# A change to a kernel

A Trainium2 kernel in Tile. Each change is traced through the code before it is run; then its result is given, and at the end why.

## The inputs

From the reference program:

~~~python
D_MODEL = 2048
BATCH = 1
SEQ = 256
DEPTH = 1
GLA_HEADS = 4
GLA_DK = D_MODEL // 8
GLA_DV = D_MODEL // 4
GLA_KEY_W = GLA_HEADS * GLA_DK
GLA_VAL_W = GLA_HEADS * GLA_DV
GLA_GATE_RANK = 16
GLA_GATE_TAU = 16.0
GLA_CHUNK = 64
CONV_CH = D_MODEL
CONV_WIDTH = 31
FFN_HIDDEN = (8 * D_MODEL + 3 * 256 - 1) // (3 * 256) * 256
RMS_EPS = 1e-6
LN_EPS = 1e-5
IN_SPLITS = (GLA_KEY_W, GLA_KEY_W, GLA_VAL_W, GLA_VAL_W, GLA_GATE_RANK, 2 * CONV_CH, 2 * D_MODEL)
IN_W = sum(IN_SPLITS)
kernel_name = 'hybrid_gla_conformer_conv_gated_merge'
_drawn_inputs = setup_inputs
def setup_inputs(seed: int = 0) -> dict:
    key = jax.random.key(seed)
    ks = jax.random.split(key, 19)
    L = DEPTH
    def nrm(k, shape, scale):
        return jax.random.normal(k, shape, jnp.float32) * scale
    return {
        'x': nrm(ks[0], (BATCH, SEQ, D_MODEL), 1.0),
        'norm_mix': 1.0 + nrm(ks[1], (L, D_MODEL), 0.02),
        'w_in': nrm(ks[2], (L, D_MODEL, IN_W), D_MODEL ** -0.5),
        'w_alpha2': nrm(ks[3], (L, GLA_GATE_RANK, GLA_KEY_W), GLA_GATE_RANK ** -0.5),
        'b_alpha2': nrm(ks[4], (L, GLA_KEY_W), 0.02),
        'gla_norm': 1.0 + nrm(ks[5], (L, GLA_VAL_W), 0.02),
        'w_o_gla': nrm(ks[6], (L, GLA_VAL_W, D_MODEL), GLA_VAL_W ** -0.5),
        'conv_w': nrm(ks[7], (L, CONV_WIDTH, CONV_CH), CONV_WIDTH ** -0.5),
        'conv_b': nrm(ks[8], (L, CONV_CH), 0.02),
        'conv_norm_g': 1.0 + nrm(ks[9], (L, CONV_CH), 0.02),
        'conv_norm_b': nrm(ks[10], (L, CONV_CH), 0.02),
        'w_pw2': nrm(ks[11], (L, CONV_CH, D_MODEL), CONV_CH ** -0.5),
        'b_pw2': nrm(ks[12], (L, D_MODEL), 0.02),
        'w_out': nrm(ks[13], (L, D_MODEL, D_MODEL), D_MODEL ** -0.5),
        'norm_ffn': 1.0 + nrm(ks[14], (L, D_MODEL), 0.02),
        'w_gate': nrm(ks[15], (L, D_MODEL, FFN_HIDDEN), D_MODEL ** -0.5),
        'w_up': nrm(ks[16], (L, D_MODEL, FFN_HIDDEN), D_MODEL ** -0.5),
        'w_down': nrm(ks[17], (L, FFN_HIDDEN, D_MODEL), FFN_HIDDEN ** -0.5),
        'norm_final': 1.0 + nrm(ks[18], (D_MODEL,), 0.02),
    }
def setup_inputs(seed=0):
    import zlib
    import numpy as np
    out = dict(_drawn_inputs(seed))
    spreads = {}
    factors = {'norm_mix': 3.376,
     'b_alpha2': 8.0,
     'gla_norm': 8.0,
     'conv_b': 16.455,
     'conv_norm_g': 56.408,
     'conv_norm_b': 62.876,
     'b_pw2': 42.136,
     'norm_ffn': 11.474,
     'norm_final': 8.073}
    for name, (base, spread) in spreads.items():
        noise = np.random.default_rng([zlib.crc32(name.encode()), seed]).standard_normal(out[name].shape)
        drawn = base * np.exp(spread * noise) if base else spread * noise
        out[name] = __import__('jax').numpy.asarray(drawn.astype(out[name].dtype))
    for name, factor in factors.items():
        out[name] = (out[name] * factor).astype(out[name].dtype)
    return out
~~~

## The kernel

This version passes the check below.

~~~python
from contextlib import ExitStack, nullcontext
from collections import deque
import concourse.bass as bass
from concourse import mybir
from concourse.masks import make_identity
from concourse._compat import with_exitstack
F32 = mybir.dt.float32
F32R = mybir.dt.float32r
AF = mybir.ActivationFunctionType
ALU = mybir.AluOpType
P = 128
T = 256
D = 2048
KT = D // P
HID = 5632
HT = HID // P
CW = 31
H = 4
NB = 512
Q0, K0, V0, R0, A0, U0, G0, GA0, GB0 = 0, 1024, 2048, 4096, 6144, 6160, 8208, 10256, 12304
P_MIX, P_CB, P_LG, P_LB, P_PB, P_GN, P_NF, P_BA = [i * 16 for i in range(8)]
LOOK = 4
RAW = 3
NA = 60
NS = 8
WARM = 10
BUD, BG, BO = 1.22, 0.95, 1.05
@with_exitstack
def trunk(ctx: ExitStack, tc, xT, par, convw, ws, wal2, nfin, out):
    nc = tc.nc
    cpool = ctx.enter_context(tc.tile_pool(name="cpool", bufs=1))
    apool = ctx.enter_context(tc.tile_pool(name="apool", bufs=NA))
    tpool = ctx.enter_context(tc.tile_pool(name="tpool", bufs=8))
    wpool = ctx.enter_context(tc.tile_pool(name="wpool", bufs=LOOK + 1))
    pacc = ctx.enter_context(tc.tile_pool(name="pacc", bufs=8, space=bass.MemoryType.PSUM))
    uid = [0]
    def nm(s):
        uid[0] += 1
        return f"{s}_{uid[0]}"
    def atile(shape, dt=F32, s="a"):
        return apool.tile(shape, dt, tag="a", name=nm(s))
    def ttile(s="t"):
        return tpool.tile([P, T], F32, tag="t", name=nm(s))
    def misc(shape=(P, 512)):
        return pacc.tile(list(shape), F32, tag="acc", name=nm("m"))
    v, sc, pe = nc.vector, nc.scalar, nc.tensor
    pr = cpool.tile([P, 8 * 16], F32, tag="pr", name="pr")
    nc.scalar.dma_start(pr, par)
    ones = cpool.tile([P, P], F32, tag="ones", name="ones")
    v.memset(ones, 1.0 / D)
    onesh = cpool.tile([P, P], F32, tag="onesh", name="onesh")
    v.memset(onesh, 1.0 / 512)
    eps6 = cpool.tile([P, 1], F32, tag="eps6", name="eps6")
    v.memset(eps6, 1e-6)
    eps5 = cpool.tile([P, 1], F32, tag="eps5", name="eps5")
    v.memset(eps5, 1e-5)
    ident = cpool.tile([P, P], F32, tag="ident", name="ident")
    make_identity(nc, ident)
    warm = misc()
    for i in range(WARM):
        pe.matmul(warm[:, 0:P], lhsT=ones, rhs=ones, start=True, stop=True)
    cw = cpool.tile([P, KT, CW], F32, tag="cw", name="cw")
    wa = []
    alr = cpool.tile([16, T], F32, tag="alr", name="alr")
    rstd = cpool.tile([P, T], F32, tag="rstd", name="rstd")
    dummy = cpool.tile([P, 1], F32, tag="dummy", name="dummy")
    ss = cpool.tile([P, 2, 5], F32, tag="ss", name="ss")
    def pcol(off, i):
        return pr[:, off + i:off + i + 1]
    def split(dst, src):
        sc.copy(dst[:, 0:T], src)
        v.tensor_tensor(dst[:, T:2 * T], src, dst[:, 0:T].bitcast(F32), op=ALU.subtract)
    tick = [0]
    order = {}
    done = set()
    class Work:
        def __init__(self):
            self.steps, self.last = deque(), 0
        def add(self, cost, fn, delay=0):
            self.steps.append((cost, fn, delay))
        def mark(self, name):
            self.add(0.0, lambda: done.add(name))
        def ready(self):
            return self.steps and self.last + self.steps[0][2] <= tick[0]
        def step(self):
            cost, fn, _ = self.steps.popleft()
            with ExitStack() as es:
                for e in "vp":
                    if e in order:
                        es.enter_context(tc.issue_after(order[e]))
                fn()
            self.last = tick[0]
            return cost
        def drain(self, name):
            while name not in done:
                self.step()
    conv_w_, gla_w_ = Work(), Work()
    credit = [0.0]
    def pump(amount):
        tick[0] += 1
        credit[0] = min(credit[0] + amount, 3.0)
        while credit[0] > 0 and (gla_w_.ready() or conv_w_.ready()):
            q = gla_w_ if gla_w_.ready() else conv_w_
            credit[0] -= q.step()
    blocks = []
    def add_block(width, nk, form, xs, evac, before=None, budget=BUD):
        blocks.append(dict(width=width, nk=nk, form=form, xs=xs, evac=evac,
                           before=before, budget=budget))
    loads = []
    staged = {}
    nload = [0]
    raws = {}
    def load_next():
        i = nload[0]
        if i >= len(loads):
            return
        nload[0] += 1
        g, e, n, k, kp, width = loads[i]
        first = i < len(blocks[0]["chunks"])
        if 0 < i and first:
            x_load(k, kp)
        if first or e == 0:
            size = n if first else 2 * n
            raw = (atile([P, NB], s="raw") if kp == 1 else
                   wpool.tile([P, 4 * NB], F32, tag="raw", name=nm("raw"), bufs=RAW))
            with tc.issue_after(order["s"]) if "s" in order else nullcontext():
                d = nc.sync.dma_start(raw[:, 0:size], ws[g, :, e:e + size])
            raws["t"] = raw
            if i == 0:
                order["s"] = d.ins
        r0 = 0 if first else e
        r = raws["t"][:, r0:r0 + n]
        if i == 0:
            x_load(k, kp)
        hi, lo = (wpool.tile([P, kp, width], F32R, tag=t, name=nm(t)) for t in ("hi", "lo"))
        fl = lambda t: t.rearrange("p k n -> p (k n)")
        order["a"] = sc.copy(fl(hi), r).ins
        gs = [x_gain(j) for j in range(k, k + kp)] if first else []
        order["v"] = v.tensor_tensor(fl(lo), r, fl(hi).bitcast(F32), op=ALU.subtract).ins
        for x in gs:
            XU.append(atile([P, 2 * T], F32R, "xu"))
            with tc.issue_after(order["a"]), tc.issue_after(order["v"]):
                split(XU[-1], x)
        staged[i] = (hi, lo)
    def run_blocks():
        group = 0
        for b in blocks:
            b["first"] = len(loads)
            kp = 2 * NB // b["width"]
            b["chunks"] = [(k, kp) for k in range(0, b["nk"], kp)]
            if b is blocks[0]:
                b["chunks"] = [(k, 1) for k in range(NS)] + b["chunks"][NS // 2:]
            for k, kp in b["chunks"]:
                at = k * b["width"]
                loads.append((group + at // (4 * NB), at % (4 * NB), kp * b["width"], k, kp, b["width"]))
            group += b["nk"] * b["width"] // (4 * NB)
        for b in blocks:
            if b["before"]:
                b["before"]()
            nch = len(b["chunks"])
            nt = b["width"] // P if b["form"] != "A" else 2
            acc = {}
            def part(c, n):
                hi, lo = staged[b["first"] + c]
                if c == 0:
                    acc[n] = pacc.tile([P, NB], F32, tag="acc", name=nm("acc"))
                a = acc[n]
                k0, kp = b["chunks"][c]
                for kk in range(kp):
                    k = k0 + kk
                    st, en = k == 0, k == b["nk"] - 1
                    x = b["xs"]()[k]
                    xh, xl = x[:, 0:T], x[:, T:2 * T]
                    if b["form"] == "A":
                        t = slice(n * P, (n + 1) * P)
                        pe.matmul(a, lhsT=xh[:, t], rhs=hi[:, kk, :], start=st, stop=False)
                        pe.matmul(a, lhsT=xh[:, t], rhs=lo[:, kk, :], start=False, stop=False)
                        last = pe.matmul(a, lhsT=xl[:, t], rhs=hi[:, kk, :], start=False, stop=en)
                    else:
                        wh = hi[:, kk, n * P:(n + 1) * P]
                        wl = lo[:, kk, n * P:(n + 1) * P]
                        if b["form"] == "M":
                            pe.matmul(a, lhsT=wh, rhs=x, start=st, stop=False)
                            last = pe.matmul(a[:, T:2 * T], lhsT=wl, rhs=xh, start=False, stop=en)
                        else:
                            a1 = a[:, 0:T]
                            pe.matmul(a1, lhsT=wh, rhs=xh, start=st, stop=False)
                            pe.matmul(a1, lhsT=wh, rhs=xl, start=False, stop=False)
                            last = pe.matmul(a1, lhsT=wl, rhs=xh, start=False, stop=en)
                order["p"] = last.ins
                if c == nch - 1:
                    b["evac"](n, acc.pop(n))
            group = LOOK if b is blocks[-1] else 1
            cs = list(range(nch))
            while cs:
                now = cs[:1] if len(cs) > group else cs
                cs = cs[len(now):]
                while nload[0] < len(loads) and nload[0] <= b["first"] + now[0] + LOOK:
                    load_next()
                for n in range(nt):
                    for c in now:
                        part(c, n)
                for c in now:
                    del staged[b["first"] + c]
                    pump(b["budget"])
    def merged_sum(a, bias=None):
        t1 = ttile("ms")
        if bias is None:
            sc.copy(t1, a[:, 0:T])
        else:
            sc.activation(t1, a[:, 0:T], AF.Identity, bias=bias)
        t2 = ttile("mt")
        v.tensor_tensor(t2, a[:, T:2 * T], t1, op=ALU.add)
        return t2
    def rms_bcast(dst, acc_t, mat, eps):
        m = misc()
        pe.matmul(m[:, 0:T], lhsT=mat, rhs=acc_t, start=True, stop=True)
        s = ttile("rs")
        sc.activation(s, m[:, 0:T], AF.Sqrt, bias=eps)
        v.reciprocal(dst, s)
    xp = []
    XU = []
    X = []
    ssum = []
    def x_load(k0, kp):
        if k0 % 2 == 0:
            xp.append(atile([P, 2, T], s="x"))
        with tc.issue_after(order["s"]):
            d = nc.sync.dma_start(xp[-1][:, k0 % 2:k0 % 2 + kp, :], xT[:, k0:k0 + kp, :])
        order["s"] = d.ins
    def x_gain(k):
        g = ttile("xg")
        v.tensor_scalar(g, xp[k // 2][:, k % 2, :], pcol(P_MIX, k), None, op0=ALU.mult)
        return g
    def x_sq(i):
        def f():
            q = atile([P, 2, T], s="sq")
            sc.activation(q, xp[i], AF.Square)
            if ssum:
                o = atile([P, 2, T], s="ssum")
                v.tensor_tensor(o, ssum[-1], q, op=ALU.add)
                ssum.append(o)
            else:
                ssum.append(q)
        return f
    def x_fold():
        f = ttile("sf")
        v.tensor_tensor(f, ssum[-1][:, 0, :], ssum[-1][:, 1, :], op=ALU.add)
        ssum.append(f)
    def x_norm():
        for i in range(8):
            conv_w_.add(0.6, x_sq(i))
        conv_w_.add(0.4, x_fold)
        conv_w_.add(1.7, lambda: rms_bcast(rstd, ssum[-1], ones, eps6), 1)
        conv_w_.mark("rstd")
        with tc.issue_after(order["s"]):
            nc.sync.dma_start(cw, convw)
        for i in range(2):
            wa.append(atile([16, NB], s="wa"))
            nc.sync.dma_start(wa[i], wal2[:, i * NB:(i + 1) * NB])
        for k in range(KT):
            conv_w_.add(0.7, x_scaled(k))
        conv_w_.mark("x")
    def x_scaled(k):
        def f():
            s = atile([P, 2 * T], F32R, "xs")
            t = ttile("xn")
            v.scalar_tensor_tensor(t, in0=xp[k // 2][:, k % 2, :], scalar=pcol(P_MIX, k), in1=rstd,
                                   op0=ALU.mult, op1=ALU.mult)
            split(s, t)
            X.append(s)
        return f
    U = {}
    YC = {}
    US = {}
    def u_tile(i):
        if i // 2 not in U:
            U[i // 2] = atile([P, 2, T], s="u")
        return U[i // 2][:, i % 2, :]
    NU = 2
    def val_evac(blk):
        def f(n, a):
            u = u_tile(4 * blk + n)
            sc.copy(u, a[:, 0:T])
            v.tensor_tensor(u, a[:, T:2 * T], u, op=ALU.add)
        return f
    def gate_evac(blk):
        def f(n, a):
            i = 4 * blk + n
            if blk == 0 and n == 0:
                conv_w_.drain("rstd")
            t = merged_sum(a)
            s = ttile("sg")
            if blk < NU:
                v.tensor_tensor(s, t, rstd, op=ALU.mult)
                sc.activation(s, s, AF.Sigmoid)
                v.tensor_tensor(s, s, rstd, op=ALU.mult)
            else:
                sc.activation(s, t, AF.Sigmoid)
            v.tensor_tensor(u_tile(i), u_tile(i), s, op=ALU.mult)
            if n % 2:
                conv(i // 2)
        return f
    def conv(p):
        def first(j):
            def f():
                if j == 0:
                    YC[p] = atile([P, 2, T], s="yc")
                i = 2 * p + j
                sc.activation(YC[p][:, j, :], u_tile(i), AF.Identity,
                              scale=cw[:, i, CW - 1:CW], bias=pcol(P_CB, i))
            return f
        def tap(d, j):
            def f():
                i = 2 * p + j
                y = YC[p][:, j, :]
                v.scalar_tensor_tensor(y[:, d:T], in0=u_tile(i)[:, 0:T - d],
                                       scalar=cw[:, i, CW - 1 - d:CW - d], in1=y[:, d:T],
                                       op0=ALU.mult, op1=ALU.add)
            return f
        conv_w_.add(0.0, first(0))
        conv_w_.add(0.0, first(1))
        for d in range(1, CW):
            for j in range(2):
                conv_w_.add(0.37, tap(d, j))
    def layernorm():
        tmp = {}
        mu = cpool.tile([P, T], F32, tag="mu", name="mu")
        rs = cpool.tile([P, T], F32, tag="lnrs", name="lnrs")
        def addup(src, i):
            def f():
                if i == 0:
                    return
                o = atile([P, 2, T], s="ls")
                v.tensor_tensor(o, tmp["s"] if i > 1 else src(0), src(i), op=ALU.add)
                tmp["s"] = o
            return f
        def fold():
            o = ttile("lf")
            v.tensor_tensor(o, tmp["s"][:, 0, :], tmp["s"][:, 1, :], op=ALU.add)
            tmp["f"] = o
        for i in range(8):
            conv_w_.add(0.6, addup(lambda j: YC[j], i))
        conv_w_.add(0.35, fold)
        def mean():
            m = misc()
            pe.matmul(m[:, 0:T], lhsT=ones, rhs=tmp["f"], start=True, stop=True)
            sc.copy(mu, m[:, 0:T])
        conv_w_.add(0, mean, 2)
        def center(i):
            def f():
                v.tensor_tensor(YC[i], YC[i], mu.unsqueeze(1).broadcast_to([P, 2, T]), op=ALU.subtract)
                q = atile([P, 2, T], s="lq")
                sc.activation(q, YC[i], AF.Square)
                tmp[i] = q
            return f
        for i in range(8):
            conv_w_.add(0.6, center(i))
            conv_w_.add(0.6, addup(lambda j: tmp[j], i))
        conv_w_.add(0.35, fold)
        conv_w_.add(1.7, lambda: rms_bcast(rs, tmp["f"], ones, eps5), 2)
        def scale(i):
            def f():
                v.tensor_tensor(YC[i], YC[i], rs.unsqueeze(1).broadcast_to([P, 2, T]), op=ALU.mult)
                for j in range(2):
                    t = 2 * i + j
                    s = ttile("us")
                    sc.activation(s, YC[i][:, j, :], AF.Silu, scale=pcol(P_LG, t), bias=pcol(P_LB, t))
                    US[t] = atile([P, 2 * T], F32R, "us")
                    split(US[t], s)
            return f
        for i in range(8):
            conv_w_.add(1.3, scale(i))
        conv_w_.mark("conv")
    QK = {}
    VT = {}
    SR = {}
    OG = {}
    def qk_evac(which, blk):
        def f_(n, a):
            h, j = (4 * blk + n) // 2, n % 2
            if j == 0:
                QK[which, h] = atile([P, 2, T], s=which)
            d = QK[which, h][:, j, :]
            f = 1.0 / 16 if which == "q" else 1.0
            sc.activation(d, a[:, 0:T], AF.Copy, scale=f)
            v.scalar_tensor_tensor(d, in0=a[:, T:2 * T], scalar=f, in1=d, op0=ALU.mult, op1=ALU.add)
        return f_
    def v_evac(h):
        def f(n, a):
            VT[h, n] = atile([P, NB], s="v")
            sc.copy(VT[h, n], a)
        return f
    def alr_evac(n, a):
        sc.copy(alr, a[0:16, 0:T])
    def pair_evac(store, fn, s, after=None):
        def mk(blk):
            def f(n, a):
                i = 4 * blk + n
                if i % 2 == 0:
                    store[i // 2] = atile([P, 2, T], s=s)
                sc.activation(store[i // 2][:, i % 2, :], merged_sum(a), fn)
                if after and n == 3:
                    after(blk)
            return f
        return mk
    ST = [dict() for _ in range(H)]
    def c4(t):
        return t.rearrange("p j (c s) -> p (j c) s", s=64)
    def gla_att(h):
        st = ST[h]
        def z():
            m = misc()
            st["m"] = m
            for j in range(2):
                i = 2 * h + j
                pe.matmul(m[:, j * T:(j + 1) * T], lhsT=wa[i // 4][:, i % 4 * P:(i % 4 + 1) * P],
                          rhs=alr, start=True, stop=True)
        def decay():
            mn = atile([P, 2, T], s="mn")
            ab = atile([P, 2, T], s="ab")
            m = st.pop("m")
            for j in range(2):
                i = 2 * h + j
                mj = m[:, j * T:(j + 1) * T]
                sc.activation(ab[:, j, :], mj, AF.Abs, bias=pcol(P_BA, i))
                v.tensor_scalar(mn[:, j, :], mj, pcol(P_BA, i), 0.0, op0=ALU.add, op1=ALU.min)
            sc.activation(ab, ab, AF.Exp, scale=-1.0)
            sc.activation(ab, ab, AF.Ln, bias=1.0)
            st.update(b=mn, ab=ab)
        def decay2():
            v.tensor_tensor(st["b"], st["b"], st.pop("ab"), op=ALU.subtract)
        def cum(d):
            def f():
                o = atile([P, 2, T], s="cs")
                a_, o_ = c4(st["b"]), c4(o)
                sc.copy(o_[:, :, 0:d], a_[:, :, 0:d])
                v.tensor_tensor(o_[:, :, d:64], a_[:, :, d:64], a_[:, :, 0:64 - d], op=ALU.add)
                st["b"] = o
            return f
        def keys():
            b = st.pop("b")
            eb = atile([P, 2, T], s="eb")
            sc.activation(eb, b, AF.Exp, scale=1.0 / 16)
            en = atile([P, 2, 2, 64], s="en")
            odd = b.rearrange("p j (c h s) -> p j c h s", h=2, s=64)[:, :, :, 1, :]
            for j in range(2):
                sc.activation(en[:, j], odd[:, j], AF.Exp, scale=-1.0 / 16)
            df = atile([P, 2, T], s="df")
            v.tensor_tensor(c4(df), c4(b)[:, :, 63:64].broadcast_to([P, 8, 64]), c4(b), op=ALU.subtract)
            st.update(eb=eb, en=en, df=df)
        def keys2():
            df = st.pop("df")
            dk = atile([P, 2, T], s="dk")
            sc.activation(dk, df, AF.Exp, scale=1.0 / 16)
            dq = atile([P, 2, 2, 64], s="dq")
            even = df.rearrange("p j (c h s) -> p j c h s", h=2, s=64)[:, :, :, 0, :]
            for j in range(2):
                sc.activation(dq[:, j], even[:, j], AF.Exp, scale=-1.0 / 16)
            st.update(dk=dk, dq=dq, qs=[], ks=[])
        def queries(j):
            def f():
                eb, q = (t[:, j, :].rearrange("p (c s) -> p c s", s=64) for t in (st["eb"], QK["q", h]))
                dq = st["dq"][:, j]
                a = atile([P, 6, 64], s="qs")
                v.tensor_tensor(a[:, 0:4:2, :], q[:, 0::2, :], dq, op=ALU.mult)
                v.tensor_tensor(a[:, 1:4:2, :], q[:, 1::2, :], eb[:, 1::2, :], op=ALU.mult)
                v.tensor_tensor(a[:, 4, :], q[:, 2, :], eb[:, 2, :], op=ALU.mult)
                v.tensor_scalar(a[:, 5, :], a[:, 3, :], eb[:, 2, 63:64], None, op0=ALU.mult)
                st["qs"].append(a)
            return f
        def prods(j):
            def f():
                eb, dk, k = (t[:, j, :].rearrange("p (c s) -> p c s", s=64)
                             for t in (st["eb"], st["dk"], QK["k", h]))
                en = st["en"][:, j]
                a = atile([P, 6, 64], s="ks")
                v.tensor_tensor(a[:, 0::4, :], k[:, 0::2, :], dk[:, 0::2, :], op=ALU.mult)
                v.tensor_tensor(a[:, 1::4, :], k[:, 1::2, :], en, op=ALU.mult)
                v.tensor_tensor(a[:, 3, :], k[:, 1, :], dk[:, 1, :], op=ALU.mult)
                v.tensor_scalar(a[:, 2, :], a[:, 0, :], eb[:, 1, 63:64], None, op0=ALU.mult)
                st["ks"].append(a)
            return f
        def att():
            m = misc()
            qs, ks = st.pop("qs"), st.pop("ks")
            for c, ko, qo in ((0, 0, 0), (1, 4, 2), (2, 2, 4)):
                for j in range(2):
                    pe.matmul(m[:, c * P:(c + 1) * P], lhsT=ks[j][:, ko:ko + 2, :],
                              rhs=qs[j][:, qo:qo + 2, :], start=j == 0, stop=j == 1)
            raw = atile([P, 3 * P], s="at")
            sc.copy(raw, m[:, 0:3 * P])
            two = raw[:, 0:2 * P].rearrange("p (a b) -> p a b", a=2)
            nc.gpsimd.affine_select(out=two, in_=two, pattern=[[0, 2], [1, P]], compare_op=ALU.is_ge,
                                    fill=0.0, base=0, channel_multiplier=-1)
            st["at"] = raw
            for x in ("eb", "en", "dk", "dq"):
                st.pop(x)
        gla_w_.add(0.0, z, 1)
        gla_w_.add(0.7, decay, 1)
        gla_w_.add(0.6, decay2, 1)
        for d in (1, 2, 4, 8, 16, 32):
            gla_w_.add(0.6, cum(d), 1)
        gla_w_.add(0.6, keys, 1)
        gla_w_.add(0.0, keys2, 1)
        gla_w_.add(0.7, queries(0), 1)
        gla_w_.add(0.7, queries(1), 1)
        gla_w_.add(0.7, prods(0), 1)
        gla_w_.add(0.7, prods(1), 1)
        gla_w_.add(0.0, att, 2)
    def gla_out(h):
        st = ST[h]
        def outp(pp):
            def f():
                at = st["at"]
                m = misc()
                for q in range(2):
                    e = 2 * pp + q
                    es = slice(e * P, (e + 1) * P)
                    o = m[:, q * T:(q + 1) * T]
                    pe.matmul(o[:, 0:P], lhsT=VT[h, 0][:, es], rhs=at[:, 0:P], start=True, stop=True)
                    pe.matmul(o[:, P:T], lhsT=VT[h, 0][:, es], rhs=at[:, 2 * P:3 * P], start=True, stop=False)
                    pe.matmul(o[:, P:T], lhsT=VT[h, 1][:, es], rhs=at[:, P:2 * P], start=False, stop=True)
                t = atile([P, 2, T], s="o")
                sc.copy(t.rearrange("p a b -> p (a b)"), m)
                q_ = atile([P, 2, T], s="oq")
                sc.activation(q_, t, AF.Square)
                st["o", pp], st["q", pp] = t, q_
            return f
        def add():
            s2 = atile([P, 2, T], s="os")
            v.tensor_tensor(s2, st.pop(("q", 0)), st.pop(("q", 1)), op=ALU.add)
            s1 = ttile("of")
            v.tensor_tensor(s1, s2[:, 0, :], s2[:, 1, :], op=ALU.add)
            st["s1"] = s1
        def norm():
            r = atile([P, T], s="orr")
            rms_bcast(r, st.pop("s1"), onesh, eps6)
            st["r"] = r
        gla_w_.add(0.0, outp(0), 2)
        gla_w_.add(0.0, outp(1), 1)
        gla_w_.add(1.0, add, 1)
        gla_w_.add(1.7, norm, 1)
    def gla_gate(h):
        st = ST[h]
        def gate(e):
            def f():
                i = 4 * h + e
                t = ttile("og")
                v.scalar_tensor_tensor(t, in0=st["o", e // 2][:, e % 2, :], scalar=pcol(P_GN, i),
                                       in1=SR[i // 2][:, i % 2, :], op0=ALU.mult, op1=ALU.mult)
                t2 = ttile("og2")
                v.tensor_tensor(t2, t, st["r"], op=ALU.mult)
                OG[i] = atile([P, 2 * T], F32R, "ogs")
                split(OG[i], t2)
            return f
        for e in range(4):
            gla_w_.add(1.0, gate(e), 1)
        gla_w_.mark(("gla", h))
    SGA, SGB = {}, {}
    MG = {}
    XR = {}
    H2 = {}
    Y2 = []
    HS = {}
    GT = {}
    HTK = {}
    sums = {}
    def o_evac(blk):
        def f(n, a):
            i = 4 * blk + n
            t = merged_sum(a)
            g = SGA[i // 2][:, i % 2, :]
            v.tensor_tensor(g, t, g, op=ALU.mult)
        return f
    def pw_evac(blk):
        def f(n, a):
            i = 4 * blk + n
            t = merged_sum(a, pcol(P_PB, i))
            u = ttile("mg")
            v.tensor_tensor(u, t, SGB[i // 2][:, i % 2, :], op=ALU.mult)
            w = ttile("mg2")
            v.tensor_tensor(w, u, SGA[i // 2][:, i % 2, :], op=ALU.add)
            MG[i] = atile([P, 2 * T], F32R, "mgs")
            split(MG[i], w)
        return f
    def out_before(blk):
        def f():
            for i in range(2 * blk, 2 * blk + 2):
                XR[i] = atile([P, 2, T], s="xr")
                nc.sync.dma_start(XR[i], xT[:, 2 * i:2 * i + 2, :])
        return f
    def out_evac(blk):
        def f(n, a):
            i = 4 * blk + n
            t = merged_sum(a)
            if i % 2 == 0:
                H2[i // 2] = atile([P, 2, T], s="h2")
            h = H2[i // 2][:, i % 2, :]
            v.tensor_tensor(h, t, XR[i // 2][:, i % 2, :], op=ALU.add)
            y = ttile("y2")
            v.tensor_scalar(y, h, pcol(P_NF, i), None, op0=ALU.mult)
            s = atile([P, 2 * T], F32R, "y2s")
            split(s, y)
            Y2.append(s)
            if i % 2 == 1:
                q = atile([P, 2, T], s="hq")
                sc.activation(q, H2[i // 2], AF.Square)
                if i > 1:
                    o = atile([P, 2, T], s="hss")
                    v.tensor_tensor(o, sums["h"], q, op=ALU.add)
                    q = o
                sums["h"] = q
            if i == 15:
                def fold():
                    fo = ttile("hf")
                    v.tensor_tensor(fo, sums["h"][:, 0, :], sums["h"][:, 1, :], op=ALU.add)
                    sums["f"] = fo
                gla_w_.add(0.0, fold)
                gla_w_.add(0.0, lambda: rms_bcast(rstd, sums["f"], ones, eps6), 6)
                gla_w_.mark("rstd2")
                for th in range(2):
                    for nb in range(4):
                        gla_w_.add(0.0, transp(th, nb), 1)
        return f
    def transp(th, nb):
        def f():
            m = misc()
            for q in range(4):
                i = 4 * nb + q
                pe.transpose(m[:, q * P:(q + 1) * P], H2[i // 2][:, i % 2, th * P:(th + 1) * P], ident)
            HTK[th, nb] = atile([P, NB], s="htk")
            sc.copy(HTK[th, nb], m)
            if th == 1 and nb == 3:
                done.add("htk")
        return f
    def ffn_gate_evac(blk):
        def f(n, a):
            gla_w_.drain("rstd2")
            t = merged_sum(a)
            g = ttile("fg")
            v.tensor_tensor(g, t, rstd, op=ALU.mult)
            GT[n] = tpool.tile([P, T], F32, tag="gt", name=nm("gt"), bufs=5)
            sc.activation(GT[n], g, AF.Silu)
        return f
    def ffn_up_evac(blk):
        def f(n, a):
            i = 4 * blk + n
            t = merged_sum(a)
            g = ttile("fu")
            v.tensor_tensor(g, GT[n], rstd, op=ALU.mult)
            hd = ttile("hd")
            v.tensor_tensor(hd, t, g, op=ALU.mult)
            HS[i] = atile([P, 2 * T], F32R, "hs")
            split(HS[i], hd)
        return f
    NFT = {}
    def down_before():
        gla_w_.drain("htk")
        for nb in range(4):
            NFT[nb] = atile([P, NB], s="nf")
            nc.sync.dma_start(NFT[nb], nfin[nb * NB:(nb + 1) * NB].partition_broadcast(P))
    def down_evac(nb):
        def f(n, a):
            h = HTK[n, nb]
            last = nb == 3
            for p, q in ((0, 256), (256, 512)) if last else ((0, 512),):
                v.tensor_tensor(h[:, p:q], a[:, p:q], h[:, p:q], op=ALU.add)
                sq = atile([P, NB], s="dq")
                c = nb + p // 256
                sc.activation(sq[:, p:q], h[:, p:q], AF.Square, accum_out=ss[:, n, c:c + 1])
            if not last:
                v.tensor_tensor(h, h, NFT[nb], op=ALU.mult)
                if nb == 2 and n == 1:
                    with tc.issue_after(order["a"]):
                        sc.activation(dummy, eps6, AF.Sqrt)
                return
            s1 = cpool.tile([P, 1], F32, tag=f"s1{n}", name=nm("s1"))
            v.reduce_sum(s1, ss[:, n, :], axis=mybir.AxisListType.X)
            s2 = cpool.tile([P, 1], F32, tag=f"s2{n}", name=nm("s2"))
            sc.activation(s2, s1, AF.Sqrt, scale=1.0 / D, bias=eps6)
            s3 = cpool.tile([P, 1], F32, tag=f"s3{n}", name=nm("s3"))
            v.reciprocal(s3, s2)
            for m in (0, 1, 3, 2):
                o = atile([P, NB], s="fin")
                if m % 3:
                    sc.mul(o, HTK[n, m], s3)
                elif m == 3:
                    v.scalar_tensor_tensor(o, in0=h, scalar=s3, in1=NFT[nb], op0=ALU.mult, op1=ALU.mult)
                else:
                    v.tensor_scalar(o, HTK[n, m], s3, None, op0=ALU.mult)
                nc.sync.dma_start(out[n * P:(n + 1) * P, m * NB:(m + 1) * NB], o)
        return f
    xu = lambda: XU
    xx = lambda: X
    def b_scaled():
        conv_w_.drain("x")
        xp.clear()
        XU.clear()
        ssum.clear()
    for blk in range(4):
        src = xu if blk < NU else xx
        add_block(NB, KT, "M", src, val_evac(blk),
                  before=b_scaled if blk == NU else None, budget=0.0 if blk == 0 else BG)
        add_block(NB, KT, "M", src, gate_evac(blk),
                  before=x_norm if blk == 0 else None, budget=BG)
    add_block(P, KT, "S", xx, alr_evac)
    for blk in range(2):
        add_block(NB, KT, "M", xx, qk_evac("k", blk))
    for blk in range(2):
        add_block(NB, KT, "M", xx, qk_evac("q", blk))
    def att_all():
        for h in range(H):
            gla_att(h)
    for h in range(4):
        add_block(NB, KT, "A", xx, v_evac(h), before=att_all if h == 0 else None)
    rk = pair_evac(SR, AF.Silu, "sr", after=lambda h: (gla_out(h), gla_gate(h)))
    for blk in range(4):
        add_block(NB, KT, "M", xx, rk(blk))
    ga = pair_evac(SGA, AF.Sigmoid, "sga")
    for blk in range(4):
        add_block(NB, KT, "M", xx, ga(blk), before=layernorm if blk == 0 else None)
    gb = pair_evac(SGB, AF.Sigmoid, "sgb")
    for blk in range(4):
        add_block(NB, KT, "M", xx, gb(blk))
    for blk in range(4):
        add_block(NB, KT, "M", lambda: OG, o_evac(blk),
                  before=(lambda: gla_w_.drain(("gla", 3))) if blk == 0 else None, budget=BO)
    for blk in range(4):
        add_block(NB, KT, "M", lambda: US, pw_evac(blk),
                  before=(lambda: conv_w_.drain("conv")) if blk == 0 else None)
    for blk in range(4):
        add_block(NB, KT, "M", lambda: MG, out_evac(blk), before=out_before(blk))
    for blk in range(11):
        add_block(NB, KT, "M", lambda: Y2, ffn_gate_evac(blk), budget=0.01)
        add_block(NB, KT, "M", lambda: Y2, ffn_up_evac(blk), budget=0.01)
    for nb in range(4):
        add_block(NB, HT, "A", lambda: HS, down_evac(nb),
                  before=down_before if nb == 0 else None, budget=0.0)
    run_blocks()
def kernel(**inputs):
    import numpy as _np
    import concourse.bacc as _bacc
    import concourse.tile as _tile
    from concourse import mybir as _mybir
    from concourse.bass_utils import run_bass_kernel_spmd as _run
    a = {k: _np.asarray(w) for k, w in inputs.items()}
    cols = lambda w: w.reshape(-1, P).T
    par = _np.concatenate([cols(a[n][0]) for n in (
        "norm_mix", "conv_b", "conv_norm_g", "conv_norm_b", "b_pw2", "gla_norm", "norm_ffn", "b_alpha2")]
        + [cols(a["b_alpha2"][0])], axis=1)
    def pack(name, cols, width=NB):
        w = a[name][0]
        for c in cols:
            k = 4 * NB // width
            b = w[:, c:c + width].reshape(-1, k, P, width).transpose(0, 2, 1, 3)
            packed.append(b.reshape(-1, P, 4 * NB))
    def span(c, n):
        return range(c, c + n, NB)
    packed = []
    for c in range(0, D, NB):
        pack("w_in", (U0 + c, G0 + c))
    pack("w_in", (A0,), P)
    for c, n in ((K0, 1024), (Q0, 1024), (V0, D), (R0, D), (GA0, D), (GB0, D)):
        pack("w_in", span(c, n))
    for name in ("w_o_gla", "w_pw2", "w_out"):
        pack(name, span(0, D))
    for c in range(0, HID, NB):
        pack("w_gate", (c,))
        pack("w_up", (c,))
    pack("w_down", span(0, D))
    feeds = {
        "xT": a["x"][0].T.reshape(KT, P, T).transpose(1, 0, 2),
        "par": par,
        "convw": a["conv_w"][0].T.reshape(KT, P, CW).transpose(1, 0, 2),
        "weights": _np.concatenate(packed),
        "w_alpha2": a["w_alpha2"][0],
        "norm_final": a["norm_final"],
    }
    nc = _bacc.Bacc("TRN2", target_bir_lowering=False, num_devices=1)
    arrays, args = {}, []
    for name, w in feeds.items():
        w = _np.ascontiguousarray(w)
        arrays[f"in_{name}_dram"] = w
        args.append(nc.dram_tensor(f"in_{name}_dram", w.shape, _mybir.dt.from_np(w.dtype),
                                   kind="ExternalInput").ap())
    args.append(nc.dram_tensor("out_0_dram", (T, D), _mybir.dt.float32, kind="ExternalOutput").ap())
    with _tile.TileContext(nc) as tc:
        trunk(tc, *args)
    r = _run(nc, [arrays], core_ids=[0])
    return r.results[0]["out_0_dram"].reshape(1, T, D)
~~~

## The check

Each version is built for the chip and then run in the instruction-level simulator with its race detector on. The run must end, and the outputs must be finite and agree with the reference within bounds. A version can fail by a data race, a semaphore race, a deadlock, NaN or inf, wrong values, a read of memory that it has not written, or a refusal by the build. The simulator fills memory that was never written with NaN and refuses most reads of bytes that still belong to an earlier tile. Tile gives a tile its slot at its first write; tiles of one tag take their slots in the order in which the code first writes them, while other ready work may be reordered; a deadlock over slots is found when the kernel is built. The race detector takes semaphore waits and drains, with what follows from them, as order. Queue order serves between TensorE's matmuls and transposes, except in the row-tile case below; on another engine it does not order a compute instruction's write after an earlier compute instruction's read, whatever the distance. It also counts as data races, when nothing orders them, two engines on one PSUM bank and 32-partition quadrant, reads included; two matmuls from different row tiles of one tiling mode into one bank and quadrant; and two Pool instructions in which different Q7 cores both read or both write the same 16 partitions, the cores being counted from each operand's start partition. A wait on an engine's compute instruction covers its earlier compute instructions. Most reads of SBUF or PSUM bytes last written under another tensor's name are refused, padding included.

## Change 1, to the kernel above

~~~diff
--- before.py
+++ after.py
@@ -21,7 +21,7 @@
 P_MIX, P_CB, P_LG, P_LB, P_PB, P_GN, P_NF, P_BA = [i * 16 for i in range(8)]
 LOOK = 4
 RAW = 3
-NA = 60
+NA = 64
 NS = 8
 WARM = 10
 BUD, BG, BO = 1.22, 0.95, 1.05
~~~

### Trace

1. The diff has one hunk. `NA = 60` becomes `NA = 64`. `NA` is read once, in `apool = ctx.enter_context(tc.tile_pool(name="apool", bufs=NA))`, so tag `"a"` of `apool` goes from 60 to 64 slots. No PSUM tag, semaphore, shape, index or instruction changes.

2. Slot size of tag `"a"`: a tag's slots take the size of its largest tile. The tiles through `atile` are `[P, 2, T]` and `[P, 2 * T]` at 2·256·4 = 2048 bytes per partition, and `[P, NB]` at 512·4 = 2048. The smaller ones are `[P, 6, 64]` and `[P, 3 * P]` at 1536, `[P, T]` at 1024, and `[P, 2, 2, 64]` at 1024. `[16, NB]` for `wa` takes 2048 on all partitions even though it covers only 16. The slot is 2048 bytes, so the pool goes from 122,880 to 131,072 bytes, a growth of 8192.

3. Does more buffering change an order or cause a stale read? Extra slots only delay reuse: each tile gets a slot at its first write and releases follow accessors as before. Tiles are held by Python references such as `XU`, `X`, `YC`, `HS`, and none is addressed by slot number. With 64 slots the 44 `HS` tiles and the rest have more room, so a slot deadlock becomes less likely. Nothing else here depends on the value 60.

4. Is there space for 8192 more bytes per partition? The other pools must be summed. `wpool`: `hi` and `lo` are `[P, kp, width]` with `kp = 2 * NB // b["width"]`, so 1024 elements, 4096 bytes; for `width` 128, `kp` is 8, also 4096. With `bufs=LOOK + 1` = 5 slots and two tags this is 40,960. `raw` is `[P, 4 * NB]` = 8192 bytes with `bufs=RAW` = 3, so 24,576. Total for `wpool`: 65,536.

5. `tpool`: tag `"t"` is `[P, T]` = 1024 bytes times 8, or 8192. Tag `"gt"` is 1024 times 5, or 5120. Total: 13,312.

6. `cpool`, one slot per tag, small tiles padded to 32 bytes: `pr`, `ones`, `onesh`, `ident` at 512 each give 2048. `cw` is 16·31·4 = 1984. `alr`, `rstd`, `mu`, `lnrs` at 1024 each give 4096. `eps6`, `eps5`, `dummy` give 96. `ss` is 40 bytes, padded to 64. The six tags `s10`, `s11`, `s20`, `s21`, `s30`, `s31` give 192. Total: 2048 + 1984 + 4096 + 96 + 64 + 192 = 8480.

7. Sum before: 122,880 + 65,536 + 13,312 + 8480 = 210,208 bytes. Sum after: 218,400 bytes. The Trainium skill's SBUF page gives 224 KiB active per partition on trn2 with 16 KiB reserved for DMA-descriptor scratch, leaving about 208 KiB, which is 212,992 bytes. The old version leaves 2784 bytes, room for one more slot of tag `"a"`. The new version is 5408 bytes over.

8. Could a miscount rescue it? Counting without the padding removes only the small tiles' excess: 28·9 bytes for the nine 4-byte tiles plus 24 for `ss`, or 276 bytes, far short of 5408. Could pools share space because their lifetimes differ? All are entered through `ctx.enter_context` at the top of `trunk` and stay open to its end, so their regions coexist. Could the scratch go unused, since every DMA is issued by `nc.sync` or `nc.scalar`? The reservation is a carveout and the code prints nothing that waives it; its absence would make the limit 229,376 and admit 218,400. `make_identity` may allocate nothing or something; it cannot lower the total.

9. PSUM stays at 8 banks in tag `"acc"`, unchanged, and no new operand exists to test for legality.

10. Weighing: the only finding is the space total, 218,400 against 212,992, and it is certain on every schedule because allocation happens at build. No ordering or value fault is introduced that could be met earlier. The forecast is a refusal by the build for lack of SBUF space; the remaining doubt is whether the 16 KiB scratch is really withheld here.

Verdict before the run: the build refuses it (chance of passing: 5 in 100).

### Result

The version was refused by the build.

~~~text
ValueError: Not enough space for pool "wpool" with 64 kb per partition, max_allocated=0 in MemoryType.SB. There was 58.5625 kb per partition left
  Pool allocated at kernel.py:34
  line 789, in kernel: trunk(tc, *args)
~~~

## Trying a fix

Step 7 found this fault: `NA = 64` adds 8 KiB to `apool`. The message's 64 kb is `wpool` as summed in step 4; 58.5625 kb is left, so 5.4375 kb is missing. One `raw` slot is 8 KiB, enough to give back.

~~~diff
--- before.py
+++ after.py
@@ -21,5 +21,5 @@
 P_MIX, P_CB, P_LG, P_LB, P_PB, P_GN, P_NF, P_BA = [i * 16 for i in range(8)]
 LOOK = 4
-RAW = 3
+RAW = 2
 NA = 64
 NS = 8
~~~

`wpool` falls to 40 + 16 = 56 KiB, which fits in 58.5625 and leaves 2.5625, the same as before the change. Each `raw` tile is last read by the second load of its pair, before the next is written in program order, so two slots cannot form a cycle. The third DMA waits for the first tile's splits. What remains is a schedule shift that exposes a slot deadlock elsewhere. Chance of passing: 93 in 100.

The patched version passed the check.

The run confirms that two `raw` slots fit and that no slot deadlock follows; the patched version was not run on a chip. The patch cures the fault, keeps `NA = 64` and gives up one tile of weight read-ahead. `LOOK = 3` would also free 8192 bytes, untested. "the second load of its pair" is false for the first block, where each load has its own tile.

## Why change 1 failed

A pool takes the slots of each tag times the tag's largest tile, and pools that are open together must fit in one partition's room side by side. The rule comes from the allocator's refusal and from the sizes in the code. With 60 slots `wpool` fitted with 2.5625 kb over, so `NA` could rise by one slot and no more while the other pools kept their sizes.

On a chip. The build refuses this version, so no program exists and nothing reaches a chip.

The trace in hindsight. The forecast was right, and its cause is the real one: steps 4 to 7 decided it. Step 7's figures are slightly off. "5408 bytes over" should be 5568, and "leaves 2784 bytes" should be 2624 with 60 slots; both differ by 160 bytes. The printed tiles do add to the 8480 bytes of step 6, so where the 160 go is not shown; step 8 left `make_identity` open, and the message does not name it. Step 4 gives `hi` and `lo` 1024 elements in every load, but the first eight loads have `kp` 1 and 512 elements; the slots still take the larger size, so its total holds. The doubt of steps 8 and 10 about the scratch is settled: without the reservation, 229,376 less 131,072, 13,312 and 8480 would leave 76,512 bytes, and `wpool` would fit. The patched version's total equals that of the kernel before the change, which is why it fits.

To carry over. When a change raises an SBUF pool's `bufs`, multiply the added slots by the largest tile of each tag without a `bufs` of its own, add these up and compare with the room left after all open SBUF pools, in bytes, against about 208 KiB per partition on trn2.
